# A change to a kernel

A Trainium2 kernel in raw Bass for eight cores. Each change is traced through the code before it is run; then its result is given, and at the end why.

## The inputs

From the reference program:

~~~python
D_MODEL = 1024
BATCH = 4
SEQ = 4096
DEPTH = 4
DEC_BATCH = 8
DEC_SEQ = 32
PAST_LEN = 2048
CHUNK = 64
N_MIXERS = 4
EXPAND = 2
D_INNER = EXPAND * D_MODEL
MLP_BLOCK = 128
MLP_GROUPS = 8
MLP_GROUP_W = D_INNER // MLP_GROUPS
SCONV_W = 3
CCONV_W = 31
POOL_WINDOWS = (2, 4, 8, 16)
POOL_GROUPS = len(POOL_WINDOWS)
POOL_GROUP_W = D_INNER // POOL_GROUPS
POOL_HIST = max(POOL_WINDOWS) - 1
EPS = 1e-6
kernel_name = "hybrid_streaming_encoder_step"
def setup_inputs(seed: int = 0) -> dict:
    key = jax.random.key(seed)
    ks = jax.random.split(key, 32)
    f32 = jnp.float32
    D, E = D_MODEL, D_INNER
    def nrm(k, shape, scale=1.0):
        return jax.random.normal(k, shape, f32) * scale
    return {
        "x_prompt": nrm(ks[0], (BATCH, SEQ, D)),
        "x_sample": nrm(ks[1], (DEC_BATCH, DEC_SEQ, D)),
        "state_conv_b": nrm(ks[2], (DEC_BATCH, SCONV_W - 1, E)),
        "state_conv_c": nrm(ks[3], (DEC_BATCH, CCONV_W - 1, E), 0.5),
        "state_pool_d": nrm(ks[4], (DEC_BATCH, POOL_HIST, E)),
        "c_prompt": nrm(ks[5], (BATCH, D)),
        "c_sample": nrm(ks[6], (DEC_BATCH, D)),
        "w_ada": nrm(ks[7], (DEPTH, D, 3 * D), 0.5 * D ** -0.5),
        "b_ada": nrm(ks[8], (DEPTH, 3 * D), 0.02),
        "g_norm": 1.0 + nrm(ks[9], (DEPTH, D), 0.02),
        "w_in_a": nrm(ks[10], (D, 3 * E), D ** -0.5),
        "ln_a_g": 1.0 + nrm(ks[11], (E,), 0.02),
        "ln_a_b": nrm(ks[12], (E,), 0.02),
        "w_s_a": nrm(ks[13], (MLP_GROUPS, MLP_BLOCK, MLP_BLOCK), MLP_BLOCK ** -0.5),
        "b_s_a": 1.0 + nrm(ks[14], (MLP_GROUPS, MLP_BLOCK), 0.02),
        "w_out_a": nrm(ks[15], (E, D), E ** -0.5),
        "w_in_b": nrm(ks[16], (D, 4 * E), D ** -0.5),
        "w_conv_b": nrm(ks[17], (SCONV_W, E), SCONV_W ** -0.5),
        "w_out_b": nrm(ks[18], (E, D), E ** -0.5),
        "w_in_c": nrm(ks[19], (D, 3 * E), D ** -0.5),
        "w_conv_c": nrm(ks[20], (CCONV_W, E), CCONV_W ** -0.5),
        "b_conv_c": nrm(ks[21], (E,), 0.02),
        "ln_c_g": 1.0 + nrm(ks[22], (E,), 0.02),
        "ln_c_b": nrm(ks[23], (E,), 0.02),
        "w_out_c": nrm(ks[24], (E, D), E ** -0.5),
        "w_in_d": nrm(ks[25], (D, 2 * E), D ** -0.5),
        "w_pool_d": nrm(ks[26], (POOL_GROUPS, POOL_GROUP_W, POOL_GROUP_W), POOL_GROUP_W ** -0.5),
        "scale_pool_d": 1.0 + nrm(ks[27], (E,), 0.1),
        "w_out_d": nrm(ks[28], (E, D), E ** -0.5),
        "g_final": 1.0 + nrm(ks[29], (D,), 0.02),
    }
~~~

## The kernel

This version passes the check below. Parts that the changes do not touch are left out, as marked.

~~~python
import numpy as np
import concourse.bass as bass
import concourse.mybir as mybir
from concourse.bass_utils import run_bass_kernel_spmd
F32 = mybir.dt.float32
BF16 = mybir.dt.bfloat16
ALU = mybir.AluOpType
AF = mybir.ActivationFunctionType
AX = mybir.AxisListType.X
XY = mybir.AxisListType.XY
D = 1024
E = 2048
# ... lines 13 to 15 left out
NPA = 1024
# ... lines 17 to 44 left out
class Signal:
    def __init__(self, nc, name, known):
        self.sem = nc.alloc_semaphore(name)
        self.n = 0
        self.at = {}
        self.known = known.get(name, {})
    def tick(self, *key, by=1):
        self.n += by
        self.at[key] = self.n
        return by
    def __getitem__(self, key):
        return self.known.get(key if isinstance(key, tuple) else (key,), 1)
class Pair:
    def __init__(self, known):
# ... lines 59 to 62 left out
        self.known = known
    def take(self, key):
        self.turn ^= 1
        self.slot[key] = self.turn
        before = self.held.get(self.turn)
        self.held[self.turn] = key
        return self.turn, before
    def of(self, key):
        return self.known["slot"].get(key, 0)
    def emptied(self, key, signals):
        name, value = self.known["out"].get(key, ("act", 1))
        return signals[name].sem, value
class Ring:
    def __init__(self, nc, known):
        self.sem = [nc.alloc_semaphore("ring_%d" % i) for i in range(NSLOT)]
        self.log = []
        self.left = {}
        self.plan = known
# ... lines 81 to 88 left out
        free, place, count, after, k = list(range(NSLOT)), {}, [0] * NSLOT, {}, 0
# ... lines 90 to 104 left out
    def slot(self, spec):
        return self.plan["place"].get(spec, (0, 16))[0]
    def landed(self, spec):
        return self.plan["place"].get(spec, (0, 16))[1]
    def after(self, spec):
        return self.plan["after"].get(spec, [])
    def used(self, spec):
        return self.plan["left"].get(spec, 1)
def build_program(known):
# ... lines 114 to 144 left out
    counts = known["counts"]
# ... lines 146 to 150 left out
    ps = Pair(known["psum"])
    ring = Ring(nc, known["ring"])
# ... lines 153 to 157 left out
    notes = {"first_bank": {}, "bank": {}}
# ... lines 159 to 171 left out
    gfT = cv("gf")
# ... lines 173 to 177 left out
    xt = [v3(xa_f, 8), v3(xb_f, 8)]
# ... lines 179 to 187 left out
    sel = sb("sel", 128)
# ... lines 189 to 205 left out
    def tf(lo, n):
        assert lo + n <= TMPW
        return tmp[:, lo:lo + n]
# ... lines 209 to 211 left out
    PS = nc.alloc_psum_tensor("ps", [128, 4096], F32)[:, :]
    PSB = v3(PS, 8)
# ... lines 214 to 255 left out
    gvs, vns, wrs = wrep.bitcast(F32), outb[:, 0:512], v3(outb[:, 512:576], 2)
    w32s = v3(histG.rearrange("p a b -> p (a b)").bitcast(F32)[:, 0:64], 2)
    SO = 24
    fx = stat[:, 0:16]
    wrepT = v3(wrep, 16)
    NRAW, NPRE = 5, 5
    def raw(c):
        return xb_f[:, c * NCOL[0]:(c + 1) * NCOL[0]]
    def pre(d):
        return ys_f.bitcast(F32)[:, d * XCOL[0]:(d + 1) * XCOL[0]]
    def blocks0(g):
        if g == 0:
            return [(0, 0, HALO, XTRA)] + [(128 + 128 * i, HALO + 128 * i, 128, 0) for i in range(8)]
        return [(128 * i, 128 * i, 128, 0) for i in range(8)]
    def gvh(bi, hf):
        return tf(GV + ((2 * bi + hf) % 3) * 1024, 1024)
    def zt0(g, c):
        t = [0, 576, 1152, 1728] if g == 0 else [1056, 528, 0]
        return tb(t[c % len(t)], NCOL[g]), len(t)
    def cut1(c):
        base = (c % 2) * 3264
        return base, base + 1088, base + 2176
    SIG, GB, RBUF, WD, SQ, YB = 0, (1088, 1664), (2240, 4480), (6720, 7232), 7744, (8320, 8896)
    ZS = [576 * i for i in range(6)]
    MEAN, RST, TT, FM, FV = 4544, 5632, (3456, 6720, 7808), 8896, 9280
    def geo2(g):
        NI = NCOL[g]
        NC = span(g, True)[1]
        WB = NC if g == 0 else NC + 30
        return NI, NC, NI - NC, NC // 2, WB // 2, WB // 2 + 12
    def even_odd(G, a, n, nb=1):
        return v3(G, 2)[:, :, a // 2:(a + n) // 2].rearrange("p r (b m) -> p b r m", b=nb)
    def pairs(ap, nb=1):
        if nb > 1 and len(ap.shape) == 3:
            return ap.rearrange("p b (m r) -> p b r m", r=2)
        return ap.rearrange("p (b m r) -> p b r m", b=nb, r=2)
    def conv_parts(WC):
        n1 = 352
        n2 = WC - n1
        return [(0, 0, 0, n1, 0), (0, 1, 0, n2, n1), (1, 2, 0, n1, 0), (1, 1, n2, n2, n1)]
    def conv_taps(ci):
        return tb(WD[ci], 1024)
    FOLDS = ((3, 2), (1, 0))
    def fold_specs(q):
        return [("pool", q), ("wT", 2 * q), ("wT", 2 * q + 1)], [("fold", 2 * q), ("fold", 2 * q + 1)]
    PV, SM, DL, PD, H3 = (0, 1152, 2304), (3456, 4608), (5760, 6848), 16, 15
    CORDER3 = [c for gq in (3, 2, 1, 0) for c in range(4 * gq, 4 * gq + 4)]
    pooled = tf(8512, 512)
# ... lines 304 to 309 stand in the diff
        bank = {}
        def weights(spec):
            ring.ask(spec)
            h.wait_ge(ring.sem[ring.slot(spec)], ring.landed(spec))
            return ring_ap(spec)
        def slot(key):
            sl, before = ps.take(key)
            if before is not None:
                h.wait_ge(*ps.emptied(before, signals))
            return sl
        def steps(sl, W, pairs_, first=True, last=True):
            ins = None
            for k, (lw, rh) in enumerate(pairs_):
                for n in range(3):
                    ins = h.matmul(PSB[:, 3 * sl + n, 0:W], lhsT=lw, rhs=rh[:, n * W:(n + 1) * W],
                                   start=(first and k == 0), stop=(last and k == len(pairs_) - 1))
            return ins
        def in_pairs(g, w, ci, late):
            ho, n = span(g, late)
            return [(w[:, kc, ci * 128:(ci + 1) * 128], hT[:, kc, ho:ho + n]) for kc in range(8)], n // 3
        def inproj(key, g, w, ci, late=False):
            sl = slot(key)
            pr, W = in_pairs(g, w, ci, late)
            steps(sl, W, pr).then_inc(pe.sem, pe.tick(*key))
        def inproj_pair(l, keys, g, ws, late=False):
            sls, before = zip(*[ps.take(k) for k in keys])
            for lo, hi in ((0, HEAD_K), (HEAD_K, 8)):
                for j in range(2):
                    if lo == 0 and before[j] is not None:
                        h.wait_ge(*ps.emptied(before[j], signals))
                    pr, W = in_pairs(g, v3(weights(ws[j][0]), 8) if lo == 0 else v3(ring_ap(ws[j][0]), 8), ws[j][1], late)
                    for kc in range(lo, hi):
                        if j == 0 and (g, l) == (0, 0):
                            h.wait_ge(*((act.sem, act["hg", kc]) if kc < NPRE else (dve.sem, dve["hs", 0, 0, kc])))
                        elif j == 0:
                            h.wait_ge(dve.sem, dve["h", g, l, kc])
                        ins = steps(sls[j], W, pr[kc:kc + 1], kc == 0, kc == 7)
                    ins.then_inc(pe.sem, pe.tick(*keys[j], *(() if hi == 8 else ("head",))))
        def norm_sums(g, l, d):
            c0, n, W = norm_span(g, l)
            h.wait_ge(act.sem, act["sq", g, l, d])
            for q in range(norm_parts(g, l)):
                ins = h.matmul(PSB[32 * q:32 * q + 32, 6, 0:W], lhsT=onesD, rhs=hT[:, d, c0 + q * W:c0 + (q + 1) * W],
                               start=(d == 0), stop=(d == 7), skip_group_check=True)
            ins.then_inc(pe.sem, pe.tick("nsum", g, l, d))
        def norm_bc(g, l):
            W = norm_span(g, l)[2]
            sl = slot(("nbc", g, l))
            h.wait_ge(act.sem, act["root", g, l])
            for q in range(3):
                ins = h.matmul(PSB[:, 3 * sl + q, 0:W], lhsT=sel[32 * q:32 * q + 32, :], rhs=tf(QD, W)[32 * q:32 * q + 32, :],
# ... lines 361 to 380 left out
        def ada_hook(l, g, i):
            tab = ADA.get((l, g), {})
            if i in tab:
                ada_mm(*tab[i])
            if i - 1 in tab:
                ada_tr(*tab[i - 1], SCR[l], tab.get(i - 3))
# ... lines 387 to 390 left out
        def mix_sums():
            h.wait_ge(landing("wsm"), 16)
            h.matmul(PSB[:, 2, 0:256], lhsT=sel[0:32, :], rhs=W32[0:32, :, 0:32], start=True, stop=True).then_inc(pe.sem, pe.tick("mixs"))
            h.wait_ge(dve.sem, dve["wmask"])
            for hf in range(2):
                ins = h.matmul(PSB[:, hf, :], lhsT=sel, rhs=W32[:, hf * 4:(hf + 1) * 4, :], start=True, stop=True)
# ... lines 397 to 590 left out
        def phase2(g):
# ... lines 592 to 620 left out
            def bcast(nm, src_o, sig, val):
                sl = slot((nm, g))
                h.wait_ge(sig.sem, val)
                for q in range(3):
                    ins = h.matmul(PSB[:, 3 * sl + q, 0:W], lhsT=sel[32 * q:32 * q + 32, :], rhs=tf(src_o, W)[32 * q:32 * q + 32, :],
# ... lines 626 to 719 left out
                        ins = steps(first[d], W, [(ws[d][:, e, :], ysT[:, e, 0:nc_])], i == 0, i == 15)
                    ins.then_inc(pe.sem, pe.tick("o", l, g, d, *(() if hi == 16 else (hi,))))
            for d in range(2):
                ring.drop(specs[d], pe.at["o", l, g, d])
            for d in range(8):
                if d >= 2:
                    w = v3(weights(specs[d]), 16)
                    sl = slot(("o", l, g, d))
                    steps(sl, W, [(w[:, e, :], ysT[:, e, 0:nc_]) for e in order]).then_inc(pe.sem, pe.tick("o", l, g, d))
                    ring.drop(specs[d], pe.n)
                if d == 1 + lag:
                    for k in range(8):
                        norm_sums(gn, ln, k)
        def last_out():
            order = eorder(3)
            holder = {}
            ws = [v3(ring_ap(("out3", d, 1)), 16) for d in range(8)]
            for d in range(8):
                ring.ask(("out3", d, 1))
            def unit(q, d, lo=0, hi=16):
                u = 8 * q + d
                if u not in bank:
                    if u % 3 == 0:
                        sl, before = ps.take(("l", u))
                        bank[u] = 3 * sl
                        if u < 6:
                            h.wait_ge(*ps.emptied(before, signals))
                    else:
                        bank[u] = bank[u - 1] + 1
                    if bank[u] in holder:
                        h.wait_ge(*holder[bank[u]])
                    holder[bank[u]] = (dve.sem, dve["res", u])
                if q == 0 and lo == 0:
                    weights(("out3", d, 1))
                for i in range(lo, hi):
                    e = order[i]
                    if u == 0:
                        h.wait_ge(dve.sem, dve["ys", 3, 1, e])
                    ins = h.matmul(PSB[:, bank[u], 0:WL], lhsT=ws[d][:, e, :], rhs=ysT[:, e, q * WL:(q + 1) * WL], start=(i == 0), stop=(i == 15))
                ins.then_inc(pe.sem, pe.tick("l", u, *(() if hi == 16 else ("head",))))
            def sums(q, d):
                h.wait_ge(act.sem, act["lsq", q, d])
                if q and d == 0:
                    h.wait_ge(dve.sem, dve["lvar", q - 1])
                for r in range(4):
                    ins = h.matmul(PSB[32 * r:32 * r + 32, 7, 0:QL], lhsT=onesD, rhs=sq_l(d)[:, r * QL:(r + 1) * QL],
                                   start=(d == 0), stop=(d == 7), skip_group_check=True)
                ins.then_inc(pe.sem, pe.tick("lsum", q, d))
            def bc(q):
                h.wait_ge(act.sem, act["lroot", q])
                h.wait_ge(dve.sem, dve["lapp", q - 1, 7] if q else dve["var", 0, 4])
                h.matmul(PSB[:, 6, 0:WL], lhsT=sel, rhs=bd_l, start=True, stop=True).then_inc(pe.sem, pe.tick("lbc", q))
            def keep_fast(k):
                for _ in range(k):
                    ins = h.matmul(PSB[:, bank[18], 0:256], lhsT=sc32f[:, 0:128], rhs=sc32f, start=True, stop=True)
                ins.then_inc(pe.sem, pe.tick("fast"))
            for d in range(6):
                unit(0, d, 0, 12)
            for u in range(28):
                if u < 24:
                    unit(u // 8, u % 8, 12 if u < 6 else 0)
                if u >= 11 and (u - 11) % 8 == 0:
                    bc((u - 11) // 8)
                if u >= 3 and u - 3 < 24:
                    sums((u - 3) // 8, (u - 3) % 8)
                if u == 26:
                    keep_fast(18)
                if u == 5:
                    for k in range(8):
                        norm_sums(0, 4, k)
            notes["bank"] = bank
        for d in range(8):
            norm_sums(0, 0, d)
        norm_bc(0, 0)
        mix_sums()
        ada_mm(0, 1)
        ada_tr(0, 1, SCR[0], None)
        keep_warm(8)
        for l in range(4):
            for g in range(2):
                (phase0, phase1, phase2, phase3)[l](g)
                if (l, g) == (3, 1):
                    last_out()
                else:
                    out_phase(l, g)
    def scalar(h):
        def warm(fn, key):
            h.activation(out=stat[:, 22:23], in_=neghalf, func=fn).then_inc(act.sem, act.tick("warm", key))
        def square(g, l, d):
            c0, n, _ = norm_span(g, l)
            h.activation(out=hT[:, d, c0:c0 + n], in_=xt[g][:, d, c0:c0 + n], func=AF.Square).then_inc(act.sem, act.tick("sq", g, l, d))
        def root(g, l):
            rows = tf(QD, norm_span(g, l)[2])[0:32 * norm_parts(g, l), :]
            h.wait_ge(dve.sem, dve["rec", g, l])
            h.activation(out=rows, in_=rows, func=AF.Sqrt).then_inc(act.sem, act.tick("root", g, l))
        def bc_out(g, l):
            _, n, W = norm_span(g, l)
            sl = ps.of(("nbc", g, l))
            h.wait_ge(pe.sem, pe["nbc", g, l])
            h.activation(out=v3(tf(RB, n), 3), in_=PSB[:, 3 * sl:3 * sl + 3, 0:W], func=AF.Copy).then_inc(act.sem, act.tick("bc", g, l))
            ps.out[("nbc", g, l)] = ("act", act.n)
        def ada_out(l, part, scr):
            h.wait_ge(pe.sem, pe["ada", l, part])
            h.activation(out=tf(scr, 256), in_=PSB[:, 6, 0:256], func=AF.Copy).then_inc(act.sem, act.tick("ada", l, part))
        def ada_hook(l, g, i):
            tab = ADA.get((l, g), {})
            if i in tab:
                ada_out(*tab[i], SCR[l])
        def phase0(g):
            for c in range(16):
                sl = ps.of(("u", g, c))
                h.wait_ge(pe.sem, pe["u", g, c])
                if g == 0 and c < NRAW:
                    h.activation(out=v3(raw(c), 3), in_=whole(g, sl), func=AF.Copy).then_inc(act.sem, act.tick("u", g, c))
# ... lines 834 to 845 left out
            first_bank = known["first_bank"].get(g, 0)
# ... lines 847 to 867 left out
            def scale_w(bi):
# ... lines 869 to 871 left out
                h.activation(out=wr, in_=W32, func=AF.Copy, scale=stat[:, (bi % 2) * 10 + 6:(bi % 2) * 10 + 7]).then_inc(act.sem, act.tick("wr", g, bi))
# ... lines 873 to 877 left out
            def sample_scale():
                h.wait_ge(landing("wss"), 64)
                h.wait_ge(pool.sem, pool["rsS"])
                h.activation(out=wrs, in_=w32s, func=AF.Copy, scale=stat[:, SO + 6:SO + 7]).then_inc(act.sem, act.tick("wrs"))
# ... lines 882 to 905 left out
        def phase1(g):
            NC = NCOL[g]
            for c in range(16):
# ... lines 909 to 913 left out
                h.activation(out=v3(tf(CG, NC), 3), in_=whole(g, sl), func=AF.Copy).then_inc(act.sem, act.tick("cg", g, c))
# ... lines 915 to 921 left out
        def phase2(g):
# ... lines 923 to 957 left out
            def bc2(nm, dst):
                sl = ps.of((nm, g))
                h.wait_ge(pe.sem, pe[nm, g])
                h.activation(out=v3(tf(dst, NC), 3), in_=PSB[:, 3 * sl:3 * sl + 3, 0:W], func=AF.Copy).then_inc(act.sem, act.tick(nm, g))
                ps.out[(nm, g)] = ("act", act.n)
            def norm_silu(c):
                t = tf(TT[c % 3], NC)
                h.wait_ge(dve.sem, dve["n2", g, c])
                h.activation(out=ysT[:, c, 0:NC].rearrange("p (m r) -> p r m", r=2), in_=v3(t, 2), func=AF.Silu,
                             scale=prmT[:, c, 4:5], bias=prmT[:, c, 5:6]).then_inc(act.sem, act.tick("n2", g, c))
            def fold_out(q, k):
                sl = ps.of(("fold", q, k))
                h.wait_ge(pe.sem, pe["fold", q, k])
                for hf in range(2):
                    o = v3(ring_ap(("fold", 2 * q + hf)), 8)[:, 2 * k:2 * k + 2, :]
                    h.activation(out=o, in_=PSB[:, 3 * sl:3 * sl + 2, 256 * hf:256 * hf + 256], func=AF.Copy).then_inc(act.sem, act.tick("fold", q, k, hf))
# ... lines 974 to 1010 left out
        def phase3(g):
            NC = span(g, True)[1]
            wd = H3 + (NC if g == 0 else NC + H3)
            for j, c in enumerate(CORDER3):
                pv = tf(PV[j % 3], PD + wd)[:, PD:PD + wd]
                if j < 3:
                    h.wait_ge(dve.sem, dve["pad", g, j])
                else:
                    h.wait_ge(dve.sem, dve["dl", g, j - 3])
                if g == 1:
                    h.activation(out=pv[:, 0:H3], in_=outP[3][:, c, :], func=AF.Copy).then_inc(act.sem, act.tick("hist", c))
                    h.activation(out=pv[:, H3 + NPA:2 * H3 + NPA], in_=stT[:, c, HS[3]:HS[3] + H3], func=AF.Copy).then_inc(act.sem, act.tick("hist", c, 1))
                sl = ps.of(("pv", g, c))
                h.wait_ge(pe.sem, pe["pv", g, c])
                for src, cc, n, nb, smp in pieces(g, sl, True):
                    h.activation(out=shp(pv[:, H3 + cc + smp * H3:H3 + cc + smp * H3 + n], nb), in_=src, func=AF.Copy).then_inc(act.sem, act.tick("pv", g, c))
                ps.out[("pv", g, c)] = ("act", act.n)
                sl = ps.of(("z3", g, c))
                h.wait_ge(pe.sem, pe["z3", g, c])
                h.activation(out=v3(ysT[:, c, 0:NC], 3), in_=whole(g, sl, True), func=AF.Silu).then_inc(act.sem, act.tick("ys3z", g, c))
                ps.out[("z3", g, c)] = ("act", act.n)
                if j % 2:
                    ada_hook(3, g, j // 2)
                    if g == 1 and j // 2 in (2, 4):
                        p = j // 2 // 2 - 1
                        h.wait_ge(pe.sem, pe["rows", p])
                        h.activation(out=pooled[:, 256 * p:256 * p + 256], in_=PSB[:, 6 + p, 0:256], func=AF.Copy).then_inc(act.sem, act.tick("rows", p))
        def out_phase(l, g):
            gn, ln, lag = norm_of(l, g)
            if l == 1:
                h.wait_ge(pe.sem, pe["bg", g, 15])
            for d in range(8):
                if l == 0 and gn == 1:
                    h.wait_ge(landing("x1%d" % d), 16)
                square(gn, ln, d)
            root(gn, ln)
            warm((AF.Gelu, AF.Silu, AF.Sigmoid, AF.Silu)[ln], (gn, ln))
        def last_out():
            for d in range(8):
                square(0, 4, d)
            for u in range(28):
                if u < 24:
                    q, d = divmod(u, 8)
                    if q:
                        h.wait_ge(pe.sem, pe["lsum", q - 1, d])
                    h.wait_ge(dve.sem, dve["res", u])
                    h.activation(out=sq_l(d), in_=xt[1][:, d, q * WL:(q + 1) * WL], func=AF.Square).then_inc(act.sem, act.tick("lsq", q, d))
                if u >= 10 and (u - 10) % 8 == 0:
                    q = (u - 10) // 8
                    h.wait_ge(dve.sem, dve["lspread", q])
# ... lines 1061 to 1068 stand in the diff
        h.wait_ge(dve.sem, dve["sc0"])
        h.activation(out=sc32[:, :, 0:2], in_=cT, func=AF.Silu).then_inc(act.sem, act.tick("silu_c"))
        for d in range(8):
            h.wait_ge(landing("x0%d" % d), 16)
            square(0, 0, d)
        h.activation(out=stat[:, 22:23], in_=sel[:, 0:1], func=AF.Sqrt).then_inc(act.sem, act.tick("warm", "root"))
        root(0, 0)
        bc_out(0, 0)
        h.wait_ge(pe.sem, pe["mixsum"])
        h.activation(out=rs_f, in_=PS[:, 0:1024], func=AF.Copy, scale=32.0).then_inc(act.sem, act.tick("rsf"))
        h.activation(out=rss_f, in_=PSB[:, 2, 0:256], func=AF.Copy, scale=32.0).then_inc(act.sem, act.tick("rssf"))
        ada_out(0, 1, SCR[0])
        for d in range(NPRE):
            h.wait_ge(dve.sem, dve["gs", 0])
            h.activation(out=hT[:, d, :], in_=pre(d), func=AF.Copy, scale=gsv(0)[:, d, 0:1]).then_inc(act.sem, act.tick("hg", d))
        warm(AF.Gelu, "start")
        for l in range(4):
            for g in range(2):
                (phase0, phase1, phase2, phase3)[l](g)
                if (l, g) == (3, 1):
                    last_out()
                else:
                    out_phase(l, g)
    def vector(h):
        def rec(g, l):
            W = norm_span(g, l)[2]
            top = 32 * norm_parts(g, l)
            rows = tf(QD, W)[0:top, :]
            h.wait_ge(pe.sem, pe["nsum", g, l, 7])
            h.tensor_scalar_add(out=rows, in0=PSB[0:top, 6, 0:W], scalar1=EPS).then_inc(dve.sem, dve.tick("var", g, l))
            h.wait_ge(dve.sem, dve.n)
            h.reciprocal(out=rows, in_=rows).then_inc(dve.sem, dve.tick("rec", g, l))
        def scale(g, l, d):
            c0, n, _ = norm_span(g, l)
            h.tensor_tensor(out=hT[:, d, c0:c0 + n], in0=xt[g][:, d, c0:c0 + n], in1=tf(RB, n), op=ALU.mult).then_inc(dve.sem, dve.tick("hs", g, l, d))
        def modulate(g, l, d):
            c0, n, _ = norm_span(g, l)
            mv, gs = modv(l), gsv(l)
            h.wait_ge(dve.sem, dve["hs", g, l, d])
            for a, b, sq_ in [(c0, c0 + n, 0)] if g == 0 else [(0, NPA, 0), (NPA, NPA + 32, 1)]:
                h.tensor_scalar(out=hT[:, d, a:b], in0=hT[:, d, a:b], scalar1=gs[:, d, sq_:sq_ + 1], scalar2=mv[:, d, sq_:sq_ + 1],
                                op0=ALU.mult, op1=ALU.add).then_inc(dve.sem, dve.tick("h", g, l, d))
        def ada_add(l, part):
            mv = modv(l)
            src = PSB[:, 7, 0:256].rearrange("p (b q r) -> p q b r", b=2, q=4)
            h.wait_ge(pe.sem, pe["adat", l, part])
            for sq_ in range(2):
                h.tensor_tensor(out=mv[:, 8 * part:8 * part + 8, sq_].rearrange("p (q b) -> p q b", q=4), in0=src[:, :, :, sq_],
                                in1=badaT[:, 8 * part:8 * part + 8, l].rearrange("p (q b) -> p q b", q=4), op=ALU.add).then_inc(dve.sem, dve.tick("mod", l, part))
# ... lines 1118 to 1121 left out
        def ada_hook(l, g, i):
            tab = ADA.get((l, g), {})
# ... lines 1124 to 1465 left out
        def out_phase(l, g):
# ... lines 1467 to 1473 left out
            for d in range(8):
                x = xt[g]
# ... lines 1476 to 1480 left out
                if g == 1:
                    xs = x[:, d, NPA:NPA + 32]
                    h.wait_ge(dve.sem, dve.n)
                    h.scalar_tensor_tensor(out=xs, in0=PSB[:, 3 * sl + 2, W - 32:W], scalar=gdiff[:, d:d + 1], in1=xs,
# ... lines 1485 to 1488 left out
                for i in plan.get(d, ()):
                    if i == 0:
                        h.wait_ge(landing("norm"), 16 * norm_turn(gn, ln) + 16)
                    scale(gn, ln, i)
                    modulate(gn, ln, i)
        def last_out():
            gate = modv(3)
            x = xt[1]
            h.tensor_reduce(out=mk_l, in_=v3(ident, 4), axis=AX, op=ALU.add).then_inc(dve.sem, dve.tick("mk_l"))
            def residual(u):
                q, d = divmod(u, 8)
                bank = known["bank"].get(u, 0)
                h.wait_ge(pe.sem, pe["l", u])
                for a, b, sq_ in ([(0, WL, 0)] if q < 2 else [(0, WL - 32, 0), (WL - 32, WL, 1)]):
                    xs = x[:, d, q * WL + a:q * WL + b]
                    h.scalar_tensor_tensor(out=xs, in0=PSB[:, bank, a:b], scalar=gate[:, 16 + d, sq_:sq_ + 1], in1=xs,
                                           op0=ALU.mult, op1=ALU.add).then_inc(dve.sem, dve.tick("res", u))
                ps.out[("l", u - u % 3)] = ("dve", dve.n)
            def rstd(q):
                h.wait_ge(pe.sem, pe["lsum", q, 7])
                h.tensor_scalar_add(out=sd_l, in0=PSB[:, 7, 0:QL], scalar1=EPS).then_inc(dve.sem, dve.tick("lvar", q))
                h.wait_ge(dve.sem, dve.n)
                h.reciprocal(out=sd_l, in_=sd_l).then_inc(dve.sem, dve.tick("lrec", q))
                h.wait_ge(dve.sem, dve.n)
                if q:
                    h.wait_ge(pe.sem, pe["lbc", q - 1])
                h.tensor_tensor(out=v3(bd_l, 4), in0=bass.AP(sd_l.tensor, sd_l.offset, [list(sd_l.ap[0]), [0, 4], [1, QL]]),
                                in1=bass.AP(mk_l.tensor, mk_l.offset, [list(mk_l.ap[0]), [1, 4], [0, QL]]), op=ALU.mult).then_inc(dve.sem, dve.tick("lspread", q))
            def apply(q, d):
                xs = x[:, d, q * WL:(q + 1) * WL]
                h.wait_ge(pe.sem, pe["lbc", q])
                h.scalar_tensor_tensor(out=xs, in0=xs, scalar=gfT[:, d:d + 1], in1=PSB[:, 6, 0:WL], op0=ALU.mult, op1=ALU.mult).then_inc(
                    dve.sem, dve.tick("lapp", q, d))
            def apply_a(d):
                c0, n, _ = norm_span(0, 4)
                if d == 0:
                    h.wait_ge(landing("norm"), 16 * norm_turn(0, 4) + 16)
                xs = xt[0][:, d, c0:c0 + n]
                h.scalar_tensor_tensor(out=xs, in0=xs, scalar=gfT[:, d:d + 1], in1=tf(RB, n), op0=ALU.mult, op1=ALU.mult).then_inc(dve.sem, dve.tick("ya", d))
            for u in range(28):
                if u < 24:
                    if u >= 12 and (u - 12) % 8 < 4:
                        for k in range(2):
                            apply((u - 12) // 8, 2 * ((u - 12) % 8) + k)
                    residual(u)
                    if u >= 10 and (u - 10) % 8 == 0:
                        rstd((u - 10) // 8)
                    if u == 5:
                        rec(0, 4)
                    for i in {9: (0,), 11: (1, 2), 14: (3, 4), 17: (5, 6), 20: (7,)}.get(u, ()):
                        apply_a(i)
# ... lines 1540 to 1546 stand in the diff
        h.memset(sel, 1.0 / 32).then_inc(dve.sem, dve.tick("sel"))
        h.memset(sc32f, 0.0).then_inc(dve.sem, dve.tick("sc0"))
        h.memset(neghalf, -0.5).then_inc(dve.sem, dve.tick("neghalf"))
        h.wait_ge(pool.sem, pool["ident"])
        with nc.allow_low_precision(reason="a 0/1 mask"):
            h.tensor_reduce(out=dmask, in_=ident.rearrange("p (r m q) -> p m r q", r=2, q=4), axis=XY, op=ALU.add).then_inc(dve.sem, dve.tick("dmask"))
        h.tensor_reduce(out=qsum[:, 0:32], in_=ident.rearrange("p (b q) -> p q b", b=4), axis=AX, op=ALU.add).then_inc(dve.sem, dve.tick("qsum", 0))
        for q in range(1, 4):
            h.wait_ge(dve.sem, dve.n)
            h.tensor_copy(out=qsum[:, 32 * q:32 * q + 32], in_=qsum[:, 0:32]).then_inc(dve.sem, dve.tick("qsum", q))
        rec(0, 0)
        h.wait_ge(landing("wsm"), 16)
        h.memset(W32[64:128, :, 0:64], 0.0).then_inc(dve.sem, dve.tick("wmask"))
        h.wait_ge(act.sem, act["bc", 0, 0])
        for d in range(NPRE):
            h.tensor_tensor(out=pre(d), in0=xt[0][:, d, :], in1=tf(RB, XCOL[0]), op=ALU.mult).then_inc(dve.sem, dve.tick("hs", 0, 0, d))
        ada_add(0, 1)
        h.wait_ge(dve.sem, dve.n)
        for d in range(NPRE, 8):
            h.scalar_tensor_tensor(out=hT[:, d, :], in0=xt[0][:, d, :], scalar=gsv(0)[:, d, 0:1], in1=tf(RB, XCOL[0]),
                                   op0=ALU.mult, op1=ALU.mult).then_inc(dve.sem, dve.tick("hs", 0, 0, d))
        ada_add(0, 0)
        h.wait_ge(dve.sem, dve.n)
        sh = modv(0)[:, 0:8, 0]
        h.tensor_copy(out=shb[:, :, 0], in_=sh).then_inc(dve.sem, dve.tick("shb0"))
        for d in range(8):
            h.wait_ge(pe.sem, pe["u4", d] if d < 7 else pe["u", 0, 4])
            h.tensor_scalar_add(out=hT[:, d, :], in0=hT[:, d, :], scalar1=modv(0)[:, d, 0:1]).then_inc(dve.sem, dve.tick("h", 0, 0, d))
            if d == 0:
                h.wait_ge(dve.sem, dve["shb0"])
                h.tensor_tensor(out=shb[:, :, 1], in0=sh, in1=shb[:, :, 0], op=ALU.subtract).then_inc(dve.sem, dve.tick("shb"))
        h.wait_ge(pe.sem, pe["ub"])
        h.tensor_reduce(out=ubias[:, 0:NRAW], in_=PSB[:, 6, 0:2 * NRAW].rearrange("p (c r) -> p c r", r=2), axis=AX, op=ALU.add).then_inc(
            dve.sem, dve.tick("ubias"))
        for l in range(4):
            for g in range(2):
                (phase0, phase1, phase2, phase3)[l](g)
                if (l, g) == (3, 1):
                    last_out()
                else:
                    out_phase(l, g)
    def gpsimd(h):
        def refill(spec, sig=None, value=None):
            for nxt in ring.after(spec):
                if spec is not None:
                    h.wait_ge(sig.sem if sig else pe.sem, value or ring.used(spec))
                if nxt[0] == "wpv":
                    h.wait_ge(landing("folded%d" % (nxt[1] % 2)), 16 * (4 - nxt[1] // 2))
                if nxt[0] == "in2":
# ... lines 1596 to 1601 left out
        def ada_hook(l, g, i):
            tab = ADA.get((l, g), {})
# ... lines 1604 to 1658 left out
            for i in range(16):
                if i % 2:
                    refill(("in2", i // 2, g))
                    refill(("in2", 8 + i // 2, g))
                    ada_hook(2, g, i // 2)
                ci = i % 2
                R = v3(tb(RBUF[ci], 4480), 8)
                G = tb(GB[ci], GW)
                if i >= 2:
                    h.wait_ge(pe.sem, pe["cv", g, i - 2])
                h.wait_ge(dve.sem, dve["gl" if g else "glu", g, i])
                for n in range(6, 16):
                    r, j = divmod(n, 8)
                    src = G[16 * j:16 * j + 16, r * GW // 2 + CO // 2:r * GW // 2 + CO // 2 + RW]
                    h.dma_start(out=R[64 * r:64 * r + 64, j, 0:RW], in_=bass.AP(src.tensor, src.offset, [list(src.ap[0]), [1, 4], [1, RW]])).then_inc(
                        landing("shift_pool%d" % ci), 16)
            qa, qb = FOLDS[g]
            ztile(0)
            ztile(1)
            fold_end(qa)
            for c in range(2, 6):
                ztile(c)
            for c in range(2, 16):
                if c + 4 < 16:
                    ztile(c + 4)
                    ada_hook(2, g, c + 4)
                    if c + 4 == 11:
                        fold_end(qb)
        def phase3(g):
            for j, c in enumerate(CORDER3):
                if j % 2:
                    refill(("wpv", c // 2, g))
                    refill(("in3", 8 + c // 2, g))
                    ada_hook(3, g, j // 2)
                    if g == 1 and j // 2 in (2, 4):
                        for q in range(4):
                            refill(("in3", 4 * (j // 2 // 2 - 1) + q))
        h.memset(ident, 0.0).then_inc(pool.sem, pool.tick("id0"))
        h.wait_ge(pool.sem, pool.n)
        h.affine_select(out=ident, in_=ident, pattern=[[-1, 128]], compare_op=ALU.not_equal, fill=1.0, base=0,
                        channel_multiplier=1).then_inc(pool.sem, pool.tick("ident"))
        h.wait_ge(landing("x05"), 16)
        refill(None)
        refill_ada(0, 1)
        refill_ada(0, 0)
        for l in range(4):
            for g in range(2):
                (phase0, phase1, phase2, phase3)[l](g)
# ... lines 1707 to 1712 stand in the diff
                h.wait_ge(dve.sem, dve["hs", 0, 0, 7])
                h.dma_start(out=tf(0, 2048), in_=ln_a_gb[1:2, :].rearrange("a n -> (a n)").partition_broadcast(128)).then_inc(landing("lb"), 16)
                h.wait_ge(pe.sem, pe["adat", 0, 0])
                h.dma_start(out=tf(2048, 1024), in_=bs_d.rearrange("a n -> (a n)").partition_broadcast(128)).then_inc(landing("bs"), 16)
                h.wait_ge(dve.sem, dve["row", "sb", 4])
                h.dma_start(out=gbc, in_=ln_a_gb[0:1, :].rearrange("a n -> (a n)").partition_broadcast(128)).then_inc(landing("ln"), 16)
                h.wait_ge(dve.sem, dve["st5", 0, 1])
                h.dma_start(out=cst[:, CST_HEAD:CST_W], in_=cst_d[:, CST_HEAD:CST_W]).then_inc(landing("cst1"), 16)
                for d in range(8):
                    h.dma_start(out=xt[1][:, d, :], in_=x_in[1][d]).then_inc(landing("x1%d" % d), 16)
                for q in range(4):
                    h.dma_start(out=w32s[32 * q:32 * q + 32, :, :], in_=ws_d.rearrange("p (a i) -> p a i", a=8)[0:32, 2 * q:2 * q + 2, 0:32]).then_inc(landing("wss"), 16)
            else:
                h.wait_ge(dve.sem, dve["vn", 1, 7, 1])
                for q in range(4):
                    h.dma_start(out=tf(BBS, 512)[32 * q:32 * q + 32, :], in_=ln_a_gb[1:2, 512 * q:512 * q + 512].rearrange("a n -> (a n)").partition_broadcast(32)).then_inc(
                        landing("lnb"), 16)
                h.wait_ge(dve.sem, dve["vrows"])
                for q in range(4):
                    h.dma_start(out=vrows[:, 512 * q:512 * q + 512], in_=gvs[32 * q:32 * q + 32, :]).then_inc(landing("vrows"), 16)
        def spread_norm(gn, ln):
            _, n, W = norm_span(gn, ln)
            k = norm_turn(gn, ln)
            h.wait_ge(act.sem, act["root", gn, ln])
            h.dma_start(out=nrow_d[k, :, 0:W], in_=tf(QD, W)[0:128:32, :]).then_inc(landing("norm_row"), 16)
            h.wait_ge(landing("norm_row"), 16 * k + 16)
            row = nrow_d[k, :, 0:W]
            h.dma_start(out=v3(tf(RB, n), 4), in_=bass.AP(row.tensor, row.offset, [[0, 128], [272, 4], [1, W]])).then_inc(landing("norm"), 16)
        def states(l, last_p, last_s):
            h.wait_ge(dve.sem, last_p)
            h.dma_start(out=st_out[l][0], in_=outP[l].rearrange("p a b -> p (a b)")).then_inc(landing("states"), 16)
            h.wait_ge(dve.sem, last_s)
            h.dma_start(out=st_out[l][1], in_=outS[l].rearrange("p a b -> p (a b)")).then_inc(landing("states"), 16)
        def phase2(g):
            NI, NC, CO, HC, WC, RW = geo2(g)
            def spread(i):
                ci = i % 2
                R = v3(tb(RBUF[ci], 4480), 8)
                G = tb(GB[ci], GW)
                if i >= 2:
                    h.wait_ge(pe.sem, pe["cv", g, i - 2])
                h.wait_ge(dve.sem, dve["gl" if g else "glu", g, i])
                for j in range(6):
                    src = G[16 * j:16 * j + 16, CO // 2:CO // 2 + RW]
                    h.dma_start(out=R[0:64, j, 0:RW], in_=bass.AP(src.tensor, src.offset, [list(src.ap[0]), [1, 4], [1, RW]])).then_inc(
                        landing("shift_sp%d" % ci), 16)
            def gather(c):
                ci = c % 2
                Y = v3(tb(YB[ci], 2 * HC), 2)
                h.wait_ge(act.sem, act["cv", g, c])
                for hf in range(2):
                    h.dma_start(out=v3(ysT[64 * hf:64 * hf + 64, c, 0:NC], 2), in_=Y[:, hf, :]).then_inc(landing("back%d" % ci), 16)
            for i in range(16):
                spread(i)
                if i >= 2:
                    gather(i - 2)
            gather(14)
            qa, qb = FOLDS[g]
            gather(15)
            for hf in range(2):
                h.wait_ge(dve.sem, dve["fold", qa, 3, hf])
                h.dma_start(out=w_dram["wpv"][2 * qa + hf], in_=ring_ap(("fold", 2 * qa + hf))).then_inc(landing("folded%d" % hf), 16)
            for hf in range(2):
                h.wait_ge(act.sem, act["fold", qb, 3, hf])
                h.dma_start(out=w_dram["wpv"][2 * qb + hf], in_=ring_ap(("fold", 2 * qb + hf))).then_inc(landing("folded%d" % hf), 16)
        def last_out():
            for u in range(24):
                if u >= 12 and (u - 12) % 8 < 4:
                    q, d = (u - 12) // 8, 2 * ((u - 12) % 8) + 1
                    h.wait_ge(dve.sem, dve["lapp", q, d])
                    h.dma_start(out=yp[d - 1:d + 1, :, NPA + q * WL:NPA + (q + 1) * WL].rearrange("d p n -> p d n"),
                                in_=xt[1][:, d - 1:d + 1, q * WL:(q + 1) * WL]).then_inc(landing("y"), 16)
                for i in {9: (0,), 11: (1, 2), 14: (3, 4), 17: (5, 6), 20: (7,)}.get(u, ()):
                    h.wait_ge(dve.sem, dve["ya", i])
                    h.dma_start(out=yp[i][:, 0:NPA], in_=xt[0][:, i, XTRA + HALO:XCOL[0]]).then_inc(landing("y"), 16)
            for d in (1, 5):
# ... lines 1789 to 1795 stand in the diff
            h.dma_start(out=xt[0][:, d, :], in_=x_in[0][d]).then_inc(landing("x0%d" % d), 16)
        h.dma_start(out=W32.rearrange("p a b -> p (a b)"), in_=ws_d).then_inc(landing("wsm"), 16)
        phase0(0)
        spread_norm(1, 0)
        phase0(1)
        spread_norm(0, 1)
        spread_norm(1, 1)
        states(1, dve["cb_p", 15], dve["cb_s", 15])
        spread_norm(0, 2)
        phase2(0)
        spread_norm(1, 2)
        phase2(1)
        spread_norm(0, 3)
        states(2, dve["cc_p", 15], dve["glu", 1, 15])
        spread_norm(1, 3)
        h.wait_ge(act.sem, act["rows", 1])
        h.dma_start(out=pd_o, in_=pooled).then_inc(landing("states"), 16)
        spread_norm(0, 4)
        last_out()
        h.wait_ge(landing("vrows"), 64)
        h.wait_ge(landing("states"), 80)
        h.wait_ge(landing("y"), 16 * 19)
        h.wait_ge(landing("y_act"), 32)
    with nc.Block() as block:
        block.tensor(tensor)
        block.scalar(scalar)
        block.vector(vector)
        block.gpsimd(gpsimd)
        block.sync(sync)
    notes["counts"] = {"pe": pe.at, "act": act.at, "dve": dve.at, "pool": pool.at}
    notes["psum"] = {"slot": ps.slot, "out": ps.out}
    notes["ring"] = ring.layout()
    return nc, notes
def kernel(**inp):
    f = lambda k: np.asarray(inp[k], dtype=np.float32)
    C = np.ascontiguousarray
    shared = {}
    def w_tiles(w, cols):
        k, n = w.shape
        return C(w.reshape(k // 128, 128, n // cols, cols).transpose(2, 1, 0, 3).reshape(n // cols, 128, (k // 128) * cols))
    wa = f("w_in_a")
    v_part = wa[:, E:2 * E].reshape(2, 4, 128, 4, 512).transpose(3, 0, 2, 1, 4).reshape(8, 128, 2048)
    shared["w_in_a"] = C(np.concatenate([w_tiles(wa[:, :E], 256), v_part, w_tiles(wa[:, 2 * E:], 256)], 0))
    for nm in "bcd":
        shared["w_in_" + nm] = w_tiles(f("w_in_" + nm), 256)
    for nm in "abcd":
        shared["w_out_" + nm] = w_tiles(f("w_out_" + nm), 128)
    wp = f("w_pool_d")
    shared["w_pv_t"] = C(f("w_in_d")[:, :E].T.reshape(8, 2, 128, D).transpose(0, 2, 1, 3).reshape(8, 128, 2048))
# ... lines 1845 to 1884 left out
    blank = {"counts": {}, "psum": {"slot": {}, "out": {}}, "ring": {"place": {}, "after": {}, "left": {}}, "first_bank": {}, "bank": {}}
# ... lines 1886 to 1903 left out
~~~

## The check

Each version is built for the chip and then run in the instruction-level simulator with its race detector on. The run must end, and the outputs must be finite and agree with the reference within bounds. A version can fail by a data race, a semaphore race, a deadlock, NaN or inf, wrong values, a read of memory that it has not written, or a refusal by the build. The simulator fills memory that was never written with NaN and refuses most reads of bytes that still belong to an earlier tile. The race detector takes semaphore waits and drains, with what follows from them, as order. Queue order serves between TensorE's matmuls and transposes, except in the row-tile case below; on another engine it does not order a compute instruction's write after an earlier compute instruction's read, whatever the distance. It also counts as data races, when nothing orders them, two engines on one PSUM bank and 32-partition quadrant, reads included; two matmuls from different row tiles of one tiling mode into one bank and quadrant; and two Pool instructions in which different Q7 cores both read or both write the same 16 partitions, the cores being counted from each operand's start partition. A wait on an engine's compute instruction covers its earlier compute instructions. Most reads of SBUF or PSUM bytes last written under another tensor's name are refused, padding included.

## Change 1, to the kernel above

~~~diff
--- before.py
+++ after.py
@@ -304,6 +304,8 @@
     WL = NCOL[1] // 3
     QL = WL // 4
     sd_l, bd_l, mk_l = tf(1600, QL), tf(1728, WL), tf(2112, 4)
+    def rb_l(d):
+        return tf(3712 + 384 * (d - 6), WL)
     def sq_l(d):
         return tb(2176 + 192 * d, WL)
     def tensor(h):
@@ -1061,8 +1063,14 @@
                     h.activation(out=bd_l, in_=bd_l, func=AF.Sqrt).then_inc(act.sem, act.tick("lroot", q))
                 if u == 5:
                     root(0, 4)
+            for d in (6, 7):
+                h.wait_ge(pe.sem, pe["lbc", 2])
+                h.activation(out=rb_l(d), in_=PSB[:, 6, 0:WL], func=AF.Copy, scale=gfT[:, d:d + 1]).then_inc(act.sem, act.tick("lrb", d))
             for d in (3, 7):
-                h.wait_ge(dve.sem, dve["lapp", 2, d])
+                if d == 3:
+                    h.wait_ge(dve.sem, dve["lapp", 2, d])
+                else:
+                    h.wait_ge(pool.sem, pool["lapp", 2, d])
                 h.dma_start(out=yp[d - 1:d + 1, :, NPA + 2 * WL:NPA + 3 * WL - 32].rearrange("d p n -> p d n"),
                             in_=xt[1][:, d - 1:d + 1, 2 * WL:3 * WL - 32]).then_inc(landing("y_act"), 16)
         h.wait_ge(landing("cst0"), 16)
@@ -1540,7 +1548,7 @@
                 else:
                     if u == 26:
                         rstd(2)
-            for d in range(8):
+            for d in range(6):
                 apply(2, d)
         h.memset(onesD, 1.0 / D).then_inc(dve.sem, dve.tick("onesD"))
         h.memset(onesE, 1.0 / E).then_inc(dve.sem, dve.tick("onesE"))
@@ -1707,6 +1715,11 @@
                 if (l, g) != (3, 1):
                     for d in range(8):
                         refill(("out%d" % l, d, g))
+        for d in (6, 7):
+            xs = xt[1][:, d, 2 * WL:3 * WL]
+            h.wait_ge(act.sem, act["lrb", d])
+            h.wait_ge(act.sem, act["lsq", 2, d])
+            h.tensor_tensor(out=xs, in0=xs, in1=rb_l(d), op=ALU.mult).then_inc(pool.sem, pool.tick("lapp", 2, d))
     def sync(h):
         def phase0(g):
             if g == 0:
@@ -1789,7 +1802,7 @@
                 h.wait_ge(dve.sem, dve["lapp", 2, d])
                 h.dma_start(out=yp[d - 1:d + 1, :, NPA + 2 * WL:NPA + 3 * WL - 32].rearrange("d p n -> p d n"),
                             in_=xt[1][:, d - 1:d + 1, 2 * WL:3 * WL - 32]).then_inc(landing("y"), 16)
-            h.wait_ge(dve.sem, dve["lapp", 2, 7])
+            h.wait_ge(pool.sem, pool["lapp", 2, 7])
             h.dma_start(out=ysm.rearrange("d p n -> p d n"), in_=xt[1][:, :, NPA:NPA + 32]).then_inc(landing("y"), 16)
         h.dma_start(out=cst[:, 0:CST_HEAD], in_=cst_d[:, 0:CST_HEAD]).then_inc(landing("cst0"), 16)
         for d in range(8):
~~~

### Trace

1. Hunks in order.
 - Hunk 1: adds `rb_l(d)`, `tf(3712 + 384 * (d - 6), WL)`, for d = 6, 7 in the `tmp` scratch.
 - Hunk 2 (ScalarE, end of `last_out`): two activations read `PSB[:, 6, 0:WL]`, scale by `gfT[:, d:d + 1]`, write `rb_l(d)` and tick `("lrb", d)`. The y DMA for d = 7 now waits on `pool["lapp", 2, 7]`.
 - Hunk 3 (VectorE): the last apply loop shrinks from 8 to 6, so `("lapp", 2, 6)` and `("lapp", 2, 7)` leave dve.
 - Hunk 4 (Pool): two `tensor_tensor` multiplies on `xt[1][:, d, 2 * WL:3 * WL]` by `rb_l(d)`, ticking `("lapp", 2, d)` on pool.
 - Hunk 5 (sync): the ysm DMA waits on pool instead of dve.

2. Sizes. `modulate` treats group 1 as columns 0..NPA plus 32, so NCOL[1] = 1056, WL = 352 and QL = 88. `sd_l` is 1600..1688, `bd_l` 1728..2080, `mk_l` 2112..2116. `sq_l(7)` starts at 2176 + 1344 = 3520 and holds 352 bf16, that is 176 words, ending at 3696. `rb_l(6)` is 3712..4064 and `rb_l(7)` is 4096..4448. There is no overlap among these, and the end lies below `pooled` at 8512..9024, so `tf`'s assert holds.

3. Are older users of 3712..4448 finished when ScalarE writes there? Phase 3 names `SM` (3456 and 4608) in this area, and `tf(RB, n)` may lie there too; RB's value is left out. The write waits for `pe["lbc", 2]`. `bc(2)` on PE first waits for `dve["lapp", 1, 7]`, issued in the VectorE loop at u = 23. Before that trip come `apply_a(7)` at u = 20 and all phase 3 VectorE work, and a wait on an engine's compute instruction covers its earlier compute instructions. The DMA that fills RB was itself waited for by `apply_a(0)` through `landing("norm")`. Closed for the printed users.

4. Who writes `rb_l` before Pool reads it? The activation ticks `("lrb", d)` and Pool does `h.wait_ge(act.sem, act["lrb", d])`. The bytes are written in full, 352 columns on 128 partitions, before the read. Both operands of the Pool multiply and its output are SBUF, so the rule that GpSimd cannot touch PSUM is kept.

5. Is the Pool write to `xt[1]` ordered after earlier accesses to columns 704..1056 of d = 6, 7? The last VectorE write is `residual(22)` and `residual(23)`. ScalarE's Square for `("lsq", 2, d)` waits on `dve["res", u]`, and Pool waits for `act["lsq", 2, d]`, which covers both the square's read and the residual. The y DMAs of the main sync loop stop at q = 1 (u up to 23 gives q at most 1), so their columns end at 704. Closed.

6. Do the DMAs still see everything? For d = 7 the ScalarE-queue DMA reads d = 6 and 7, both Pool results; the pool wait for `("lapp", 2, 7)` covers `("lapp", 2, 6)`. For d = 3 it reads d = 2 and 3, covered by `dve["lapp", 2, 3]`. The ysm DMA reads all eight d. Its pool wait covers 6 and 7, and for 0..5 the sync loop `for d in (1, 5)` has already waited on `dve["lapp", 2, 5]`, which is the last of VectorE's six. DMA counts are unchanged: `"y"` still 19 and `"y_act"` still 2. Closed.

7. Could the waits form a cycle? ScalarE waits on PE `lbc 2`; PE waits on ScalarE `("lroot", 2)`, issued at u = 26, before the new lines. Pool waits only on ScalarE. ScalarE's d = 7 DMA then waits on Pool, with both `lrb` activations already issued. The Pool instructions follow its refills, which were already due to complete. No cycle is visible.

8. Is the activation legal? `AF.Copy` with a [128, 1] scale operand is a form the Trainium skill's ScalarE page describes, PSUM input is allowed, and the fp32 SBUF output is plain. `gfT` has already been consumed by VectorE's `lapp`, which PE's wait chain covers, so its load has landed by then.

9. Bank 6 itself. `bc(2)` writes it:
 `h.matmul(PSB[:, 6, 0:WL], lhsT=sel, rhs=bd_l, ...)` with tick `("lbc", 2)`.
 Two engines now read it afterwards. VectorE: `h.wait_ge(pe.sem, pe["lbc", q])` with q = 2, followed by `scalar_tensor_tensor(... in1=PSB[:, 6, 0:WL] ...)` for d = 0..5. ScalarE: `h.wait_ge(pe.sem, pe["lbc", 2])`, followed by `activation(out=rb_l(d), in_=PSB[:, 6, 0:WL], ...)` for d = 6, 7.
 Question: is there any wait that puts one engine's reads after the other's?

10. Walk both queues after `lbc 2`. On VectorE, after `rstd(2)` at u = 26 (tick `("lspread", 2)`), the loop ends and `apply(2, 0)` to `apply(2, 5)` run; the only wait in each is on pe `lbc 2`. No act or pool wait is among them. On ScalarE, u = 26 waits on `dve["lspread", 2]`, runs the Sqrt that ticks `("lroot", 2)`, and u = 27 adds nothing for ScalarE. Then come the two new activations, waiting only on pe `lbc 2`. The first dve wait after them is `dve["lapp", 2, 3]`, placed after both activations, so it orders nothing before them. `("lspread", 2)` precedes `lbc 2` and so precedes all of VectorE's applies.
 Both engines are thus released by the same PE increment. ScalarE's two reads of bank 6 and VectorE's six are unordered in both directions.

11. Do they hit the same quadrants? Both use `PSB[:, 6, 0:WL]`: all 128 partitions, columns 0..352, one bank, all four quadrants. The Trainium skill's PSUM page says ScalarE reading with VectorE reading on one bank and quadrant raises `PSUM_COLLISION`, even read against read. The check counts the same pair as a data race, "reads included". Reading the same data is therefore no excuse, and unlike the old code, where only VectorE read bank 6 after `lbc 2`, two engines are now on it.

12. Other bank 6 and 7 users near the end. PE writes after `bc(2)`: none to bank 6 (u = 27 is the last trip and `sums(2, 7)` at u = 26 writes bank 7). `keep_fast` writes `bank[18]` at u = 26, ahead of `bc(2)`, and touches neither `tmp` nor bank 6 as a group bank. No second fault is seen here.

13. Weighing. The scratch placement, Pool handoff, DMA waits and counts close. The unordered ScalarE and VectorE reads of PSUM bank 6, both released by `lbc 2` and both lasting hundreds of nanoseconds, do not close on any printed line; no schedule-independent order exists between them. The data would be right if the reads did not collide, so no value fault is expected first. Forecast: the race detector reports a PSUM bank conflict between the `lrb` activation and an `apply(2, d)`.

Verdict before the run: it fails with a data race (chance of passing: 4 in 100).

### Result

The version failed with a data race.

~~~text
PsumBankConflict: PSUM bank conflict (core 0): DVE READ(ps) and the earlier Activation READ(ps) both use PSUM bank 6, partitions 0-31, and nothing orders them: the earlier instruction is Activation instruction #800 and engine DVE is only synchronized with Activation instructions through #799.
Prior Instruction I-18903 : ACT Activation out=[dt.float32@tmp_set+3712:[[9792, 128], [1, 352]]] in=[dt.float32@ps_set+3072:[[4096, 128], [1, 352]], 0, dt.float32@cst_sb_set+150:[[1097, 128], [1, 1]], 0] func=ActivationFunctionType.Copy  update:S[act]++1
Current Instruction I-21660 : DVE TensorScalarPtr out=[dt.float32@xb_sb_set+704:[[8448, 128], [1, 352]]] in=[dt.float32@xb_sb_set+704:[[8448, 128], [1, 352]], dt.float32@cst_sb_set+144:[[1097, 128], [1, 1]], dt.float32@ps_set+3072:[[4096, 128], [1, 352]]] op0=AluOpType.mult reverse0=False op1=AluOpType.mult reverse1=False apply_transpose=False is_tensor_scalar_addr=False is_scalar_tensor_tensor=True is_tensor_tensor_scan=False negate_second_output=False  update:S[dve]++1
~~~

## Trying a fix

Steps 9 to 11 found this fault: Activation #800, the `rb_l(6)` copy at `tmp` 3712, and the DVE `apply(2, 0)` at `xb` 704 both read bank 6, with DVE synchronized only through #799. A repair can order both copies before all six applies; waiting there leaves Pool's multiplies free beside them.

~~~diff
--- before.py
+++ after.py
@@ -1549,4 +1549,5 @@
                     if u == 26:
                         rstd(2)
+            h.wait_ge(act.sem, act["lrb", 7])
             for d in range(6):
                 apply(2, d)
~~~

The wait for `act["lrb", 7]` covers both ScalarE reads, so every VectorE read of bank 6 follows them. No cycle forms: the copies need only `lbc 2`, whose VectorE inputs `lspread` for q = 2 and `lapp` 1, 7 precede the new wait, and ScalarE waits for `lapp` 2, 3 only after both copies. Semaphore totals and space stay unchanged. The remaining risk is a left-out user of `tmp` 3712 to 4448, which the first error could have hidden. Chance of passing: 92 in 100.

The patched version passed the check.

The run confirms that `act["lrb", 7]` orders both ScalarE reads before the six applies, and that nothing left out clashed with `rb_l`; the patched version was not run on a chip. The patch cures the fault and keeps the Pool multiplies. It gives up any overlap of `apply(2, 0)` to `apply(2, 5)` with the two copies, which sharing bank 6 rules out anyway.

## Why change 1 failed

Two engines on one PSUM bank and 32-partition quadrant conflict even when both only read, unless a wait orders one engine's access after the other's. The check states this rule, and the Trainium skill's PSUM page agrees. Before the change, only VectorE read bank 6 after `bc(2)`, so the wait for `lbc 2` was enough.

On a chip the results could be wrong where the reads overlap: that page measured ScalarE-read with VectorE-read raising the error, and wrong data in overlapping reads. This kernel on a chip: not run.

The trace in hindsight. The trace's forecast was right. Steps 10 and 11 decided it and hold: the first shows that no wait orders the two queues, the second supplies the rule for reads against reads. The message also settles the inferred sizes of step 2: 352 columns, and `tmp` offset 3712. Step 3 rested on the left-out value of `RB`, and step 12 on the left-out place of `sc32f`. The patched version keeps the scratch buffers and the Pool handoff, and the check raised nothing against them. The trace named no second fault, and none showed.

To carry over. When part of a PSUM consumer's work moves to a second engine, check that some wait orders the two engines' reads of that bank and quadrant; a shared wait on the matmul does not, even though both only read.
